# A change to a kernel

A Trainium2 kernel in raw Bass. Each change is traced through the code before it is run; then its result is given, and at the end why.

## The inputs

From the reference program:

~~~python
D_MODEL = 1024
BATCH = 1
SEQ = 1024
DEPTH = 1
N_MIXERS = 4
GROUP_W = D_MODEL // N_MIXERS
D_MIX = N_MIXERS * GROUP_W
NORM_EPS = 1e-6
POOL_WINDOWS = (2, 4, 8, 16)
POOL_CG = GROUP_W // 4
HEAD_DIM = 64
ATT_HEADS = GROUP_W // HEAD_DIM
ATT_KV_HEADS = 2
ATT_WINDOW = 128
ATT_BLOCK = 128
CONV_W = 3
RWKV_HEAD = 64
RWKV_HEADS = GROUP_W // RWKV_HEAD
LORA_W = 32
LORA_A = 32
LORA_V = 32
LORA_G = 64
RWKV_GN_EPS = 64e-5
N_A = GROUP_W
N_B = (ATT_HEADS + 2 * ATT_KV_HEADS) * HEAD_DIM
N_C = 3 * GROUP_W
N_D = 3 * GROUP_W + LORA_W + LORA_A + LORA_G
N_IN = N_A + N_B + N_C + N_D
N_GROUPS = 4
EXP_PER_GROUP = 8
N_EXPERTS = N_GROUPS * EXP_PER_GROUP
TOP_K_IN_GROUP = 2
D_EXPERT = 128
kernel_name = 'hybrid_parallel_heads_hmoe'
~~~

The reference program's inputs, by name, type and shape:

~~~text
x: float32 [1, 1024, 1024]
c: float32 [1, 1024]
w_ada: float32 [1, 1024, 6144]
b_ada: float32 [1, 6144]
norm1_g: float32 [1, 1024]
norm2_g: float32 [1, 1024]
w_in: float32 [1, 1024, 2432]
w_out: float32 [1, 1024, 1024]
pool_w: float32 [1, 4, 64, 64]
pool_scale: float32 [1, 256]
attn_sinks: float32 [1, 4]
conv_w: float32 [1, 3, 256]
rwkv_mu: float32 [1, 896]
rwkv_w0: float32 [1, 256]
rwkv_w2: float32 [1, 32, 256]
rwkv_a0: float32 [1, 256]
rwkv_a2: float32 [1, 32, 256]
rwkv_g2: float32 [1, 64, 256]
rwkv_k_k: float32 [1, 256]
rwkv_k_a: float32 [1, 256]
rwkv_r_k: float32 [1, 256]
rwkv_ln_g: float32 [1, 256]
rwkv_ln_b: float32 [1, 256]
rwkv_v0: float32 [0, 256]
rwkv_v1: float32 [0, 256, 32]
rwkv_v2: float32 [0, 32, 256]
moe_w_grp: float32 [1, 1024, 4]
moe_b_grp: float32 [1, 4]
moe_w_exp: float32 [1, 1024, 32]
moe_b_exp: float32 [1, 32]
moe_w_gate: float32 [1, 32, 1024, 128]
moe_w_up: float32 [1, 32, 1024, 128]
moe_w_down: float32 [1, 32, 128, 1024]
final_g: float32 [1024]
~~~

## The kernel

This version passes the check below. Parts that the changes do not touch are left out, as marked.

~~~python
# ... lines 1 to 4 stand in the diff
F32 = mybir.dt.float32
I32 = mybir.dt.int32
U32 = mybir.dt.uint32
ALU = mybir.AluOpType
ACT = mybir.ActivationFunctionType
AX = mybir.AxisListType
ds = bass.ds
P = 128
D = 1024
T = 1024
KD = D // P
NT = T // P
HD = 64
CH = 64
PAD = 16
TW = T + PAD
EPS = 1e-6
# ... lines 22 to 34 left out
ORDER = [B_Q, B_Q + 1, B_KEY, B_VAL, B_POOL, B_POOL + 1, *range(B_BG, NB), *range(B_R, B_POOL)]
# ... lines 36 to 38 left out
COL_POOL, COL_ATT, COL_CONV, COL_RWKV = 0, 256, 768, 1536
ZB = 7
R_ADA, R_G1, R_G2, R_MU, R_W0, R_A0, R_KK, R_KA, R_RK, R_LNG, R_LNB, R_PS, R_CW, NR = \
# ... lines 42 to 47 stand in the diff
    return (3, 5, 7, 8)[m]
class Chain:
    def __init__(self, eng, sem):
        self.eng, self.sem, self.base, self.n, self.loop = eng, sem, 0, 0, None
    def at(self):
        return self.base + self.n if self.loop is None else self.loop[0] * self.loop[1] + (self.base + self.n)
# ... lines 54 to 56 left out
    def wait(self):
        self.eng.wait_ge(self.sem, self.at())
    def step(self, ins):
        self.note(ins)
        self.wait()
    def enter(self, reg, per):
        self.base, self.n, self.loop = self.base + self.n, 0, (reg, per)
# ... lines 64 to 66 left out
        self.base, self.n, self.loop = self.base + per * turns, 0, None
def build(nc, w, out):
    ctx = ExitStack()
    with ctx:
        def sb(name, shape, dt=F32):
            return ctx.enter_context(nc.sbuf_tensor(name, shape, dt))
        def sem(name):
            return ctx.enter_context(nc.semaphore(name))
        PS = [ctx.enter_context(nc.psum_tensor(f"bank{i}", [P, 512], F32)) for i in range(8)]
        xn2_d = nc.dram_tensor("xn2_d", [T, D], F32, kind="Internal")
        y_d = nc.dram_tensor("y_d", [2 * T, D], F32, kind="Internal")
        REG_P = sb("REG_P", [P, NB * TW])
        REG_W = sb("REG_W", [P, 15360])
        REG_Y = sb("REG_Y", [P, 8192])
# ... lines 81 to 88 left out
        hT, o = area(REG_W, 0, KD, T)
        A_ATT = o
        xsq, o = area(REG_W, o, 2, D)
        xin, _ = area(REG_Y, 0, NT, D)
        A_WIN = 15360 - 2 * KD * P
        win, _ = area(REG_W, A_WIN, 2, KD, P)
        ada, _ = area(REG_P, 0, 4, KD, 512)
# ... lines 96 to 107 left out
        acc, o = area(REG_P, 4 * KD * 512, 4, 512)
# ... lines 109 to 154 left out
        x1, o = area(REG_P, 0, NT, D)
        xn2, o = area(REG_P, o, 2, D)
# ... lines 157 to 163 left out
        for reg, at in places:
# ... lines 165 to 174 left out
        fg, o = area(REG_Y, o, D)
# ... lines 176 to 198 left out
        yab = [area(REG_W, j * 2 * D, 2, D)[0] for j in range(NT - 1)] + [area(REG_P, NT * D, 2, D)[0]]
        ident = sb("ident", [P, P])
        bones = sb("bones", [P, P])
        tri = sb("tri", [P, P])
        ones = sb("ones", [P, P])
# ... lines 204 to 213 left out
        mhalf = sb("mhalf", [P, 8])
        prow = sb("prow", [NR, P])
        pc = sb("pc", [P, NR])
# ... lines 217 to 221 left out
        cc = sb("cc", [P, KD])
        ct = sb("ct", [P, KD])
        mod = sb("mod", [P, 48])
        s1 = sb("s1", [P, KD])
        s2 = sb("s2", [P, KD])
        hp = sb("hp", [P, 8])
        brk = sb("brk", [P, 2, P])
        gtb = sb("gtb", [P, 2, D])
        diag = sb("diag", [P, 2, P])
        b0 = sb("b0", [P, 2])
        ss = sb("ss", [P, 2])
        rs = sb("rs", [P, 2])
        mx = sb("mx", [P, 4])
        nm = sb("nm", [P, 4])
        es = sb("es", [P, 4])
        sm = sb("sm", [P, 4])
        rd = sb("rd", [P, 4])
        nrm = sb("nrm", [P, 8])
        nrp = sb("nrp", [P, 8])
        nrT = sb("nrT", [8, P])
        S = sb("S", [P, 5, 2, HD])
# ... lines 243 to 253 left out
        def mskb():
            return msk[:, :, :].rearrange("p a t -> p (a t)").unsqueeze(1).to_broadcast([P, 4, 2 * CH])
        def identb(n):
            return identq[:, :].unsqueeze(1).to_broadcast([P, n, CH])
        v = {n: w[n] for n in w}
        xd = v["x"].rearrange("b t d -> (b t) d")
# ... lines 260 to 266 stand in the diff
                 "w_go w_tanh w_lora w_th w_tha w_sg w_gg w_L w_exp w_sq w_ss w_nrm w_nrp w_nrt w_nrT w_nrb w_nbu "
                 "w_ops w_tok w_tka w_abp w_ab w_akp w_ak w_bl w_x1 w_xp w_xa w_xta w_t1p w_t1 w_x2p w_x2t w_w1p w_w1 w_uzp w_uz "
                 "w_rgp w_G w_re w_pre w_hp w_S w_yp w_y w_mean w_yc w_bonp w_bon w_yT "
                 "wo_ld xr_ld op_ps op_x1 op_xn op_tp op_ta op_td op_lg op_lgd "
# ... lines 271 to 273 left out
                 "rt_c rt_e1 rt_e2 rt_oh f_go ov_go f_x2 f_o").split()
        s = {n: sem(n) for n in names}
        s_ada = [sem(f"ld_ada{i}") for i in range(4)]
# ... lines 277 to 284 left out
        ada_v = v["w_ada"].rearrange("l (p k) n -> (l p) k n", k=KD)
# ... lines 286 to 291 left out
        def _(sp):
            def row(n, r, k):
                return sp.dma_start(prow[r:r + k, :], v[n])
            sp.dma_start(cc[:, :], v["c"].rearrange("b (p k) -> (b p) k", k=KD)).then_inc(s["ld_c"], 16)
            def load_ada(b):
                sp.dma_start(ada[:, b], ada_v[:, :, b * 512:(b + 1) * 512]).then_inc(s_ada[b], 16)
# ... lines 298 to 314 stand in the diff
                    for n in range(2):
                        c0 = COL_ATT + (b - B_Q + 2 * n) * HD
# ... lines 317 to 331 left out
            sp.wait_ge(s["const_ready"], 1)
# ... lines 333 to 338 left out
            sp.dma_start(sink[:, :], v["attn_sinks"].to_broadcast([P, 4])).then_inc(s["ld_misc"], 16)
            sp.dma_start(rbias[:, 0:GROUPS], v["moe_b_grp"].to_broadcast([P, GROUPS])).then_inc(s["ld_misc"], 16)
            sp.dma_start(rbias[:, GROUPS:], v["moe_b_exp"].to_broadcast([P, E])).then_inc(s["ld_misc"], 16)
            sp.dma_start(wr[:, :, 0:GROUPS], v["moe_w_grp"].rearrange("l (k p) n -> (l p) k n", p=P)).then_inc(s["ld_misc"], 16)
            sp.dma_start(wr[:, :, GROUPS:], v["moe_w_exp"].rearrange("l (k p) n -> (l p) k n", p=P)).then_inc(s["ld_misc"], 16)
            for i in range(2):
                sp.dma_start(gtb[:, i], v["b_ada"][:, (2 + 3 * i) * D:(3 + 3 * i) * D].to_broadcast([P, D])).then_inc(s["ld_misc"], 16)
            sp.wait_ge(s["acc_ready"], 4)
            for i in range(2, NB):
                sp.wait_ge(s["proj_ps"], i - 1)
                load_win(i)
                for h in range(2 * (i - 4), 2 * (i - 4) + 2) if 4 <= i < 12 else ():
                    if h >= 2:
                        sp.wait_ge(s["acb_ready"], h - 1)
                    sp.dma_start(adb[:, h % 2], ada_v[:, :, 2048 + h * 256:2304 + h * 256]).then_inc(s_ada[h % 2], 16)
# ... lines 354 to 357 left out
            for j in range(NT):
                sp.dma_start(x1[:, j], xd[j * P:(j + 1) * P, :]).then_inc(s["xr_ld"], 16)
            def load_expert(u, e, done):
                for dst, src in ((wg, wg_v), (wu, wu_v), (wd, wd_v)):
                    if isinstance(e, int):
                        sp.dma_start(dst[u], src[:, e]).then_inc(done, 16)
                    else:
                        sp.dma_start(dst[u].unsqueeze(1), src[:, ds(e, 1)]).then_inc(done, 16)
            for e in range(5):
                load_expert(e, e, s_w[e])
            for j in range(NT):
                sp.wait_ge(s["op_xn"], j + 1)
                sp.dma_start(xn2_d[j * P:(j + 1) * P, :], xn2[:, j % 2]).then_inc(s_st[j % 2], 16)
# ... lines 371 to 373 left out
            sp.dma_start(fg, v["final_g"].rearrange("(o n) -> o n", o=1).to_broadcast([P, D])).then_inc(s["xr_ld"], 16)
# ... lines 375 to 388 left out
            for j in range(NT):
                for n in range(2):
                    sp.dma_start(yab[j][:, n], y_d[n * T + j * P:n * T + (j + 1) * P, :]).then_inc(s_w[j], 16)
            for j in range(NT):
                sp.wait_ge(s["f_o"], j + 1)
                sp.dma_start(outd[j * P:(j + 1) * P, :], yab[j][:, 0]).then_inc(s_fo, 16)
            sp.wait_ge(s_fo, 16 * NT)
        @block.gpsimd
        def _(gp):
            ch = Chain(gp, s["chain_pool"])
            def keep(o_, in_, pattern, base, cm, op=ALU.is_ge, fill=0.0):
                ch.step(gp.affine_select(out=o_, in_=in_, compare_op=op, fill=fill, base=base, pattern=pattern,
                                         channel_multiplier=cm))
            ch.note(gp.memset(ident[:, :], 0.0))
            ch.note(gp.memset(pw[:, :, :], 0.0))
            ch.note(gp.memset(bones[:, :], 0.0))
            ch.step(gp.memset(ones[:, :], 1.0))
            keep(ident[:, :], ident[:, :], [[-1, P]], 0, 1, ALU.not_equal, 1.0)
            ch.note(gp.memset(bones[0:64, 0:64], 1.0))
            ch.step(gp.memset(bones[64:P, 64:P], 1.0))
            gp.memset(mhalf[:, :], -0.5).then_inc(s["const_ready"], 1)
            gp.wait_ge(s["const_ready"], 1)
# ... lines 411 to 420 stand in the diff
            ch.step(gp.memset(lmf, 0.0))
            for l in range(6):
# ... lines 423 to 427 left out
            for c in range(2):
# ... lines 429 to 431 left out
                ch.step(gp.tensor_copy(identq[rr, :], ident[rr, rr]))
            ch.step(gp.iota(disti, pattern=[[1, 2 * P]], base=-P, channel_multiplier=-1))
# ... lines 434 to 450 left out
            gp.wait_ge(s["sh_ps"], 1)
# ... lines 452 to 458 left out
            for c in range(2):
                u = pT[:, B_POOL + c]
                src, dst, steps = u, pm1, 2 + 2 * c
                for n in range(steps):
# ... lines 463 to 470 left out
                    src, dst = dst, (pm2 if dst is pm1 else pm1)
# ... lines 472 to 487 left out
            def turn(m):
                for l in range(1, 6):
# ... lines 490 to 493 left out
                    gp.tensor_tensor(bl[:, l % 2], ab[:, :, 0, :], lmask[:, l:l + 1, :].to_broadcast([P, 8, CH]), ALU.mult)\
# ... lines 495 to 499 left out
            norm_power(front_norm(0))
            for m in range(TURNS):
# ... lines 502 to 508 stand in the diff
            gp.wait_ge(s_st[0], 16 * NT // 2)
            gp.wait_ge(s_st[1], 16 * NT // 2)
# ... lines 511 to 515 left out
            def pause():
                ch.note(gp.tensor_tensor(junk[:, :], mhalf[:, 0:1], mhalf[:, 0:1], ALU.mult))
# ... lines 518 to 563 left out
                gp.wait_ge(s["ov_sc"], i * 16 + 16)
                gather_overflow(i + (E + 1))
                gp.sem_inc(s["ov_go"], 1)
# ... lines 567 to 573 stand in the diff
                return pe.matmul(o_, l, r, start=start, stop=stop, skip_group_check=True)
            def columns(out_, sums, n):
                for q in range(n):
                    last = mm(out_[:, q:q + 1], sums[:, q * P:(q + 1) * P], ones[:, 0:1])
                return last
# ... lines 579 to 609 stand in the diff
            def shift_columns():
                for b in range(2):
                    pe.wait_ge(s["acc_ready"], b + 3)
                    last = columns(PS[7][:, 4 * b:4 * b + 4], acc[:, b], 4)
                last.then_inc(s["sh_ps"], 1)
            def shifted_out(i):
                pe.wait_ge(s["sh_ready"], 1)
                for k in range(KD):
                    last = mm(PS[6 - i][:, 0:1], win[:, i, k, :], mod[:, M_SH1 + k:M_SH1 + k + 1], k == 0, k == KD - 1)
                last.then_inc(s["proj_ps"], 1)
            def second_block():
                pe.wait_ge(s_win[1], 32)
                for k in range(KD):
# ... lines 623 to 626 left out
                    for h in range(2):
                        last = mm(PS[2 + h][:, :], win[:, 1, k, :], hT[:, k, h * 512:(h + 1) * 512], k == 0, k == KD - 1)
                    last.then_inc(s["proj_k"], 1)
                shifted_out(1)
            def project(par, loads, done, mid=None, shifted=False):
                pe.wait_ge(s_win[par], loads)
                if done is not None:
                    pe.wait_ge(s["proj_act"], done)
                    pe.wait_ge(s["proj_dve"], done)
                for k in range(KD):
# ... lines 637 to 643 stand in the diff
            def scores(nb):
                first = isinstance(nb, int) and nb == 0
                k0 = 1 if first else 0
                ks = slice(nb * P + (PAD - P * (1 - k0)), nb * P + PAD + P) if isinstance(nb, int) else \
# ... lines 648 to 652 left out
                for h in range(4):
                    last = mm(PS[4 + h // 2][:, (h % 2) * 256 + k0 * P:(h % 2) * 256 + 256], qz[:, h, :], pT[:, B_KEY, ks])
# ... lines 655 to 660 left out
            def flip_probs(nb, par, nxt=True):
                k0 = 1 if isinstance(nb, int) and nb == 0 else 0
# ... lines 663 to 670 left out
            def outputs(nb, par):
                k0 = 1 if isinstance(nb, int) and nb == 0 else 0
# ... lines 673 to 700 left out
            def beside(g, u, gates):
# ... lines 702 to 786 left out
            def pairs(left, m, done):
                for n in range(2):
                    for hh in range(2):
                        at = (n * 2 + hh) * P
# ... lines 791 to 801 left out
            def turn(m):
# ... lines 803 to 867 left out
                for n in range(2):
                    for hh in range(2):
                        at = (n * 2 + hh) * HD
# ... lines 871 to 879 left out
                for n in range(2):
                    for hh in range(2):
                        at = (n * 2 + hh) * HD
# ... lines 883 to 892 left out
                for c in range(2):
                    wait("w_G", 2, c + 1)
                    wait("w_re", 2, c + 1)
                    for n in range(2):
                        for h in range(4):
                            i, at = n * 4 + h, (n * 2 + h // 2) * HD
# ... lines 899 to 905 left out
                for n in range(2):
                    for c in range(2):
# ... lines 908 to 910 left out
                        for h in range(4):
                            at = (n * 2 + h // 2) * HD
                            last = mm(PS[2 + c][hb(h), at:at + HD], G[hb(h), n, c, h // 2, :], S[hb(h), i % 5, h // 2, :], False, True)
                        last.then_inc(s["w_hp"], 1)
                        for h in range(4):
                            at = (n * 2 + h // 2) * HD
# ... lines 917 to 943 left out
            for j in range(NT):
                if j + 1 < NT:
                    out_main(j + 1)
                pe.wait_ge(s["op_xn"], j + 1)
# ... lines 948 to 964 left out
            mm(PS[7][:, 256:256 + NT * E], ones[:, :], flat).then_inc(s["rt_pos"], 1)
# ... lines 966 to 1011 left out
        def _(act):
            def fn(o_, i_, f=ACT.Copy, **kw):
                return act.activation(o_, i_, f, **kw)
            act.wait_ge(s["ld_c"], 16)
            fn(ct[:, :], cc[:, :], ACT.Tanh, scale=0.5).then_inc(s["silu_t"], 1)
            def square(j):
# ... lines 1018 to 1040 stand in the diff
                    pT[:, ds(blk, 1), PAD:PAD + 512].rearrange("p o t -> p (o t)")
                if blk is None and i in MIXED:
                    b = ORDER[i]
                    fn(dst, PS[2 * par][:, :], scale=om[:, b:b + 1]).then_inc(s["proj_act"], 1)
                else:
                    fn(dst, PS[2 * par][:, :]).then_inc(s["proj_act"], 1)
            def queries(nb):
                first = isinstance(nb, int) and nb == 0
                k0 = 1 if first else 0
                tok = slice(nb * P + PAD, nb * P + PAD + P) if isinstance(nb, int) else ds(nb * P + PAD, P)
                at = slice(nb * P + PAD - P * (1 - k0), nb * P + PAD + P) if isinstance(nb, int) else ds(nb * P + (PAD - P), 2 * P)
# ... lines 1052 to 1057 left out
                fn(vs[:, k0 * P:], pT[:, B_VAL, at]).then_inc(s["att_q"], 1)
            def values(nb, par):
                k0 = 1 if isinstance(nb, int) and nb == 0 else 0
                act.wait_ge(s["att_vps"], nb + 1)
                fn(vt[:, par, k0:, :], PS[6][:, k0 * P:256].rearrange("p (a b) -> p a b", b=P)).then_inc(s["att_v"], 1)
            def exps(nb, par):
                k0 = 1 if isinstance(nb, int) and nb == 0 else 0
# ... lines 1065 to 1067 left out
                fn(es[:, :], es[:, :], ACT.Exp).then_inc(s["att_p"], 1)
            def flipped(nb):
                k0 = 1 if isinstance(nb, int) and nb == 0 else 0
# ... lines 1071 to 1074 left out
            for i in range(2):
                act.wait_ge(s["b0_ready"], i + 1)
                fn(pT[:, ORDER[i], PAD:PAD + 512], PS[2 * i][:, :], ACT.Identity, bias=b0[:, i:i + 1]).then_inc(s["proj_act"], 1)
# ... lines 1078 to 1099 left out
            for i in range(4):
                c, h = i // 2, i % 2
                act.wait_ge(s["pool_ps"], c + 1)
                fn(yT[:, c, h * 512:(h + 1) * 512], PS[6 + h][:, :], scale=pc[:, R_PS + c:R_PS + c + 1]).then_inc(s["pool_y"], 1)
# ... lines 1104 to 1107 left out
            def squash(m):
# ... lines 1109 to 1115 left out
                fn(lt[64:128, :], z6[64:128, :], ACT.Tanh, scale=0.5).then_inc(s["w_tanh"], 1)
                for p in range(2):
                    last = fn(sq[:, p], pT[:, B_K + p, PAD + m * W2:PAD + (m + 1) * W2], ACT.Square,
                              scale=pc[:, R_KK + p:R_KK + p + 1])
                last.then_inc(s["w_sq"], 1)
            def rates(m):
                for i, (dst, done) in enumerate(((lw, "w_th"), (aa, "w_tha"))):
                    act.wait_ge(s["w_lora"], 3 * m + i + 1)
                    for p in range(2):
                        last = fn(dst[:, p], PS[6 + i][:, p * W2:(p + 1) * W2], ACT.Tanh, scale=0.5,
                                  bias=hp[:, 2 * i + p:2 * i + p + 1])
                    last.then_inc(s[done], 1)
            def out_gate(m):
                act.wait_ge(s["w_lora"], 3 * m + 3)
                fn(gg[:, m % 3].rearrange("p a t -> p (a t)"), PS[7][:, :]).then_inc(s["w_gg"], 1)
            def decays(m):
# ... lines 1132 to 1134 left out
                fn(iP, Lc, ACT.Exp, scale=-1.0).then_inc(s["w_exp"], 1)
            def squares(m):
                act.wait_ge(s["w_yc"], m + 1)
                fn(sqt, yb, ACT.Square).then_inc(s["w_sq"], 1)
            def turn(m):
# ... lines 1140 to 1142 left out
                for i, (dst, bank) in enumerate(((bt, 2), (kt, 3), (vt_, 2))):
                    wait("w_tok", 4, i + 1)
                    fn(dst.rearrange("p n d -> p (n d)"), PS[bank][:, :]).then_inc(s["w_tka"], 1)
                wait("w_tok", 4, 4)
                fn(wk[:, :, 1, :], PS[3][:, :].rearrange("p (i d) -> p i d", d=HD)).then_inc(s["w_tka"], 1)
                for n in range(2):
                    wait("w_xp", 2, n + 1)
                    fn(xx[:, 4 * n:4 * n + 4, :], PS[2 + n][:, 0:256].rearrange("p (h t) -> p h t", h=4)).then_inc(s["w_xa"], 1)
# ... lines 1151 to 1153 left out
                fn(wk[:, :, 0, :], PS[6][:, :].rearrange("p (i d) -> p i d", d=HD)).then_inc(s["w_w1"], 1)
# ... lines 1155 to 1169 left out
                for n in range(2):
                    wait("w_uzp", 2, n + 1)
                    fn(uz[:, 4 * n:4 * n + 4].rearrange("p h a d -> p (h a d)"), PS[n][:, :], scale=-1.0).then_inc(s["w_uz"], 1)
                if more:
                    decays(m + 1)
                for i in range(4):
                    n, c = i // 2, i % 2
                    wait("w_hp", 4, i + 1)
                    for p in range(2):
                        at = (n * 2 + p) * HD
                        last = fn(S[:, (4 * m + i + 1) % 5, p, :], PS[2 + c][:, at:at + HD], scale=pend[:, m % 2, p, i:i + 1])
                    last.then_inc(s["w_S"], 1)
                    if n == 1:
                        wait("w_yp", 2, c + 1)
                        fn(yb.rearrange("p q (n c t) -> p n q c t", n=2, c=2)[:, :, :, c, :],
# ... lines 1185 to 1192 left out
            def modulated(dst, j, count, tr, done, bank=4):
                act.wait_ge(s[tr], count)
                for k in range(4):
                    last = fn(dst[:, k, :], PS[bank][:, k * P:(k + 1) * P], ACT.Identity, scale=s2[:, k:k + 1],
                              bias=mod[:, M_SH2 + k:M_SH2 + k + 1])
# ... lines 1198 to 1204 stand in the diff
            act.wait_ge(s["rt_e1"], 2)
            fn(small["e2"], small["e2"], ACT.Exp).then_inc(s["rt_e2"], 1)
            act.wait_ge(s["rt_n"], 1)
# ... lines 1208 to 1212 left out
            def hidden(e, par, pre="m_", free=True):
# ... lines 1214 to 1216 left out
                fn(th[:, par, :], PS[2 + par][:, 0:P], ACT.Tanh, scale=0.5).then_inc(s[pre + "th"], 1)
# ... lines 1218 to 1223 left out
            n_ov = act.value_load(idy[0:1, 0:1], min_val=1, max_val=OVT)
            with act.Fori(0, n_ov) as i:
                modulated(xt[:, 0], 0, i + (E + 1), "m_tx", "m_xa", 0)
                hidden(i + E, 0, free=False)
            for j in range(NT):
# ... lines 1229 to 1235 stand in the diff
            tt, ts, stt = dve.tensor_tensor, dve.tensor_scalar, dve.scalar_tensor_tensor
            def flat3(ap):
                return ap.rearrange("p a t -> p (a t)")
            dve.wait_ge(s["ld_c"], 16)
# ... lines 1240 to 1277 stand in the diff
            ch.note(ts(hp[:, 0:4], pc[:, R_W0:R_W0 + 4], 0.5, None, ALU.mult))
            ch.note(ts(hp[:, 4:6], pc[:, R_KA:R_KA + 2], 0.5, None, ALU.mult))
            ch.note(ts(hp[:, 6:8], pc[:, R_KA:R_KA + 2], -0.5, 1.0, ALU.mult, ALU.add))
# ... lines 1281 to 1302 stand in the diff
            dve.wait_ge(s["sh_ps"], 1)
            tt(mod[:, 0:8], PS[7][:, 0:8], pc[:, 0:8], ALU.add).then_inc(s["sh_ready"], 1)
# ... lines 1305 to 1311 stand in the diff
            dve.wait_ge(s["sel_ready"], 1)
            dve.reciprocal(rc16[:, :, :], rc16[:, :, :]).then_inc(s["rt_c"], 1)
            def projected(i, par, blk=None):
                dve.wait_ge(s["proj_ps"], i + 1)
                dst = pT[:, ORDER[i], PAD + 512:PAD + 1024] if blk is None else \
                    pT[:, ds(blk, 1), PAD + 512:PAD + 1024].rearrange("p o t -> p (o t)")
                if blk is not None or i not in MIXED:
                    dve.tensor_copy(dst, PS[2 * par + 1][:, :]).then_inc(s["proj_dve"], 1)
                    return
                b = ORDER[i]
                mu = pc[:, R_MU + b:R_MU + b + 1]
                ch.step(ts(dst, PS[2 * par + 1][:, :], om[:, b:b + 1], None, ALU.mult))
# ... lines 1324 to 1326 left out
                stt(hi, PS[2 * par + 1][:, 0:511], mu, hi, ALU.mult, ALU.add).then_inc(s["proj_dve"], 1)
# ... lines 1328 to 1331 left out
            def softmax(nb, par):
                k0 = 1 if isinstance(nb, int) and nb == 0 else 0
# ... lines 1334 to 1342 left out
                ts(nm[:, :], mx[:, :], -1.0, None, ALU.mult).then_inc(s["att_nm"], 1)
# ... lines 1344 to 1349 left out
            def flipped(nb):
                k0 = 1 if isinstance(nb, int) and nb == 0 else 0
# ... lines 1352 to 1354 left out
            dve.wait_ge(s["ss_ready"], NT)
            dve.wait_ge(s["hT_tr"], NT)
# ... lines 1357 to 1360 left out
            for i in range(2):
                dve.wait_ge(s["b0_ready"], i + 1)
                ts(pT[:, ORDER[i], PAD + 512:PAD + 1024], PS[2 * i + 1][:, :], b0[:, i:i + 1], None, ALU.add).then_inc(s["proj_dve"], 1)
# ... lines 1364 to 1366 left out
            def half_blocks(n, loads):
                if not isinstance(n, int) or n >= 1:
                    dve.wait_ge(s["mod2_ps"], n)
                for par in range(2):
                    dve.wait_ge(s_ada[par], loads)
                    summed(acb[:, par], adb[:, par], "acb_ready")
            def gate_columns(n):
                dve.wait_ge(s["mod2_ps"], n + 1)
                dst = gtb[:, n // 6, (n % 2) * 512:(n % 2 + 1) * 512]
                tt(dst, dst, PS[6][:, :], ALU.add).then_inc(s["mod2_ready"], 1)
            def mod_columns(n):
                dve.wait_ge(s["mod2_ps"], n + 1)
                tt(mod[:, ds(n * 4 + 16, 4)], PS[6][:, 0:4], pc[:, ds(n * 4 + 16, 4)], ALU.add).then_inc(s["mod2_ready"], 1)
# ... lines 1380 to 1423 left out
            def sigmoid(m):
                dve.wait_ge(s["w_tanh"], m + 1)
                ts(lt[64:128, :], lt[64:128, :], 0.5, 0.5, ALU.mult, ALU.add).then_inc(s["w_sg"], 1)
# ... lines 1427 to 1463 left out
            def centred(m):
                dve.wait_ge(s["w_mean"], m + 1)
                stt(flat3(yb), PS[5][:, :], -1.0 / HD, flat3(yb), ALU.mult, ALU.add).then_inc(s["w_yc"], 1)
# ... lines 1467 to 1476 left out
            def turn(m):
# ... lines 1478 to 1516 left out
                for c in range(2):
                    wait("w_rgp", 2, c + 1)
                    tt(G[:, :, c].rearrange("p n q d -> p n q d"), PS[2 + c][:, 256:512].rearrange("p (n q d) -> p n q d", n=2, q=2),
                       identq[:, :].unsqueeze(1).unsqueeze(1).to_broadcast([P, 2, 2, CH]), ALU.add).then_inc(s["w_G"], 1)
# ... lines 1521 to 1545 left out
            def modulated(dst, count, tr, done, bank=5):
                dve.wait_ge(s[tr], count)
                for k in range(4, KD):
                    last = ts(dst[:, k, :], PS[bank][:, (k - 4) * P:(k - 3) * P], s2[:, k:k + 1],
                              mod[:, M_SH2 + k:M_SH2 + k + 1], ALU.mult, ALU.add)
                last.then_inc(s[done], 1)
            for j in range(NT):
                dve.wait_ge(s["op_ps"], j + 1)
                if j >= 2:
                    dve.wait_ge(s_st[j % 2], 16 * (j // 2))
                for h in range(2):
                    ch.note(tt(xn2[:, j % 2, h * 512:(h + 1) * 512], PS[2 * (j % 2) + h][:, :], gtb[:, 0, h * 512:(h + 1) * 512],
# ... lines 1558 to 1564 stand in the diff
                dve.wait_ge(s["op_lg"], j + 1)
                tt(lg[:, j], PS[6][:, 0:GROUPS + E], rbias[:, :], ALU.add).then_inc(s["op_lgd"], 1)
            dve.wait_ge(s["op_lgd"], NT)
            q = small
            def b3(ap, n):
                return ap.unsqueeze(2).to_broadcast([P, NT, n])
            def row3(ap, n):
                return ap.unsqueeze(1).to_broadcast([P, NT, n])
            L = lg[:, :, 0:GROUPS]
            X = lg[:, :, GROUPS:]
            def pick(vals, n, top, where, hot):
# ... lines 1576 to 1578 left out
                ch.step(ts(key, key, -64.0, 64.0, ALU.mult, ALU.add))
# ... lines 1580 to 1598 left out
            ch.step(dve.tensor_reduce(q["gp"], rt["gb"], AX.X, ALU.add))
# ... lines 1600 to 1620 left out
            ts(idy[:, 0:1], rt["ci"][:, E - 1:E], 1.0, None, ALU.max).then_inc(s["rt_n"], 1)
            sides = [(rt["oh1"], q["i1"], q["g1"], q["q1"], q["b1"], q["c1"], rt["tmp"]),
                     (rt["oh2"], q["i2"], q["g2"], q["q2"], q["b2"], q["c2"], rt["ky"])]
            def step(f):
                for n, side in enumerate(sides):
                    ch.note(f(n, *side))
                ch.wait()
# ... lines 1628 to 1647 left out
            for c in range(4):
                r = slice(4 * c, 4 * c + 4)
                tt(lanes[:, r], i128.unsqueeze(1).to_broadcast([P, 4, CAP]),
                   tif[:, 1, r].unsqueeze(2).to_broadcast([P, 4, CAP]), ALU.is_equal).then_inc(s["rt_hot"], 1)
# ... lines 1652 to 1666 left out
            def hidden(e, par, pre="m_", free=True):
# ... lines 1668 to 1671 left out
                stt(ac[:, par, :], a1[:, par, :], 0.5, PS[2 + par][:, P:2 * P], ALU.mult, ALU.mult).then_inc(s[pre + "act"], 1)
# ... lines 1673 to 1696 left out
            def sums(j):
                dve.wait_ge(s_w[j], 48 * (E // RING) + 32)
                ch.step(tt(x1[:, j], x1[:, j], yab[j][:, 0], ALU.add))
                tt(x1[:, j], x1[:, j], yab[j][:, 1], ALU.add).then_inc(s["f_x2"], 1)
# ... lines 1701 to 1707 stand in the diff
                dve.wait_ge(s["f_x2"], j + 1)
                stt(yab[j][:, 0], x1[:, j], rs[:, j % 2:j % 2 + 1], fg, ALU.mult, ALU.mult).then_inc(s["f_o"], 1)
_INS = ["x", "c", "w_ada", "b_ada", "norm1_g", "norm2_g", "w_in", "w_out", "pool_w", "pool_scale", "attn_sinks", "conv_w",
        "rwkv_mu", "rwkv_w0", "rwkv_w2", "rwkv_a0", "rwkv_a2", "rwkv_g2", "rwkv_k_k", "rwkv_k_a", "rwkv_r_k", "rwkv_ln_g",
        "rwkv_ln_b", "moe_w_grp", "moe_b_grp", "moe_w_exp", "moe_b_exp", "moe_w_gate", "moe_w_up", "moe_w_down", "final_g"]
def kernel(**inputs):
    import numpy as _np
    import concourse.bacc as _bacc
    from concourse import mybir as _mybir
    from concourse.bass_utils import run_bass_kernel_spmd as _run
# ... lines 1718 to 1723 left out
    out = nc.dram_tensor("out_dram", (1, T, D), F32, kind="ExternalOutput").ap()
# ... lines 1725 to 1727 left out
~~~

## The check

Each version is built for the chip and then run in the instruction-level simulator with its race detector on. The run must end, and the outputs must be finite and agree with the reference within bounds. A version can fail by a data race, a semaphore race, a deadlock, NaN or inf, wrong values, a read of memory that it has not written, or a refusal by the build. The simulator fills memory that was never written with NaN and refuses most reads of bytes that still belong to an earlier tile.

## Change 1, to the kernel above

~~~diff
--- before.py
+++ after.py
@@ -1,4 +1,5 @@
 from contextlib import ExitStack
+import math
 import numpy as np
 import concourse.bass as bass
 from concourse import mybir
@@ -42,6 +43,8 @@
     0, 48, 56, 64, 71, 73, 75, 77, 79, 81, 83, 85, 87, 93
 M_SH1, M_SC1, M_GT1, M_SH2, M_SC2, M_GT2 = 0, 8, 16, 24, 32, 40
 TURNS = NT // 2
+ROOT = 1.0 / math.isqrt(D)
+assert math.isqrt(D) ** 2 == D
 def front_norm(m):
     return (1, 2, 4, 6)[m]
 def tail_norm(m):
@@ -260,7 +263,7 @@
         outd = out.rearrange("b t d -> (b t) d")
         names = ("ld_c ld_prm ld_misc const_ready sel_ready chain_pool chain_dve  "
                  "prm_t prm_ready silu_t mod1_ps mod1_ready mod2_ps mod2_ready "
-                 "ss_ready ms_ready rstd_ready xn_ready hT_tr hT_act hT_dve sh_ps sh_ready b0_ready "
+                 "ss_ready ld_ada3h rstd_ready xn_ready hT_tr hT_lo hT_hi sh_ps sh_ready b0_ready "
                  "proj_k proj_ps proj_act proj_dve pad_ready acc_ready acb_ready "
                  "att_q att_qk att_vps att_v  att_nm att_p att_pn att_tp att_tpa att_tpd att_o att_y "
                  "pool_d pool_ps pool_y conv_y  "
@@ -298,17 +301,18 @@
             def load_x(j):
                 sp.dma_start(xin[:, 2 * j:2 * j + 2], xd[2 * j * P:2 * (j + 1) * P, :].rearrange("(n p) d -> p n d", p=P))                    .then_inc(s_x[j], 16)
             load_x(0)
+            load_x(1)
             load_ada(2)
-            load_x(1)
+            load_x(2)
             rows = [("b_ada", R_ADA, 48), ("norm1_g", R_G1, 8), ("norm2_g", R_G2, 8), ("rwkv_mu", R_MU, 7),
                     ("rwkv_w0", R_W0, 2), ("rwkv_a0", R_A0, 2), ("rwkv_k_k", R_KK, 2), ("rwkv_k_a", R_KA, 2),
                     ("rwkv_r_k", R_RK, 2), ("rwkv_ln_g", R_LNG, 2), ("rwkv_ln_b", R_LNB, 2), ("pool_scale", R_PS, 2)]
             for name, r, k in rows:
                 sp.dma_start(prow[r:r + k, :], v[name].rearrange("l (r n) -> (l r) n", n=P)).then_inc(s["ld_prm"], 16)
             sp.dma_start(prow[R_CW:R_CW + 6, :], v["conv_w"].rearrange("l c (r n) -> (l c r) n", n=P)).then_inc(s["ld_prm"], 16)
-            load_ada(3)
-            load_x(2)
             load_x(3)
+            sp.dma_start(ada[:, 3, 0:4], ada_v[:, 0:4, 3 * 512:4 * 512]).then_inc(s_ada[3], 16)
+            sp.dma_start(ada[:, 3, 4:8], ada_v[:, 4:8, 3 * 512:4 * 512]).then_inc(s["ld_ada3h"], 16)
             def load_win(i):
                 b, u = ORDER[i], i % 2
                 if B_Q <= b < B_KEY:
@@ -411,10 +415,18 @@
             def power(out_, in_, n, ready, done, count):
                 gp.wait_ge(s[ready], count)
                 gp.tensor_tensor(out_, in_, mhalf[:, 0:n], ALU.pow).then_inc(s[done], 1)
-            def rstd(j):
-                power(rs[:, j % 2:j % 2 + 1], ss[:, j % 2:j % 2 + 1], 1, "ms_ready", "rstd_ready", j + 1)
+            def rstd(j, phase):
+                gp.wait_ge(s["ss_ready"], phase * NT + j + 1)
+                sj = ss[:, j % 2:j % 2 + 1]
+                ch.step(gp.tensor_scalar(sj, sj, EPS, None, ALU.add))
+                gp.tensor_tensor(rs[:, j % 2:j % 2 + 1], sj, mhalf[:, 0:1], ALU.pow).then_inc(s["rstd_ready"], 1)
             for j in range(NT):
-                rstd(j)
+                rstd(j, 0)
+                gp.wait_ge(s["rstd_ready"], j + 1)
+                if j >= 2:
+                    gp.wait_ge(s["hT_tr"], j - 1)
+                gp.affine_select(out=diag[:, j % 2], in_=rs[:, j % 2:j % 2 + 1].to_broadcast([P, P]), compare_op=ALU.is_equal,
+                                 fill=0.0, base=0, pattern=[[-1, P]], channel_multiplier=1).then_inc(s["xn_ready"], 1)
             keep(tri[:, :], ones[:, :], [[1, P]], -1, -1)
             keep(mskf[:, 1, :], ones[:, :], [[1, P]], 0, -1)
             ch.step(gp.tensor_copy(mskf[:, 0, :], tri[:, :]))
@@ -502,7 +514,7 @@
                 turn(m)
             norm_power(tail_norm(TURNS - 1))
             for j in range(NT):
-                power(rs[:, j % 2:j % 2 + 1], ss[:, j % 2:j % 2 + 1], 1, "ms_ready", "rstd_ready", NT + j + 1)
+                rstd(j, 1)
             gp.wait_ge(s["op_ps"], NT)
             ch.step(gp.memset(xg, 0.0))
             gp.wait_ge(s["rt_ld"], 1)
@@ -567,7 +579,7 @@
             gp.wait_ge(s_sc[1], 16 * E // 2)
             gp.sem_inc(s["f_go"], 1)
             for j in range(NT):
-                power(rs[:, j % 2:j % 2 + 1], ss[:, j % 2:j % 2 + 1], 1, "ms_ready", "rstd_ready", 2 * NT + j + 1)
+                rstd(j, 2)
         @block.tensor
         def _(pe):
             def mm(o_, l, r, start=True, stop=True):
@@ -579,31 +591,35 @@
             def x_columns(j):
                 pe.wait_ge(s["xn_ready"], j + 1)
                 if j >= 2:
-                    pe.wait_ge(s["hT_act"], j - 1)
-                    pe.wait_ge(s["hT_dve"], j - 1)
+                    pe.wait_ge(s["hT_lo"], j - 1)
+                    pe.wait_ge(s["hT_hi"], j - 1)
                 for k in range(KD):
                     last = mm(PS[2 * (j % 2) + k // 4][:, (k % 4) * P:(k % 4 + 1) * P], xin[:, j, k * P:(k + 1) * P],
                               diag[:, j % 2, :])
                 last.then_inc(s["hT_tr"], 1)
             pe.wait_ge(s["const_ready"], 1)
-            for j in range(4):
+            for j in range(5):
                 x_columns(j)
             pe.wait_ge(s["ld_prm"], 16 * 13)
             pe.transpose(PS[7][:, 0:NR], prow[:, :], ident[0:NR, 0:NR]).then_inc(s["prm_t"], 1)
             pe.wait_ge(s["acc_ready"], 1)
             columns(PS[6][:, 8:12], acc[:, 2], 4)
-            x_columns(4)
-            x_columns(5)
+            for j in range(5, NT):
+                x_columns(j)
+            pe.wait_ge(s["ld_ada3h"], 16)
+            for q in range(4):
+                for k in range(KD - 2, KD):
+                    mm(PS[6][:, 12 + q:13 + q], ada[:, 3, k, q * P:(q + 1) * P], cc[:, k:k + 1], k == KD - 2, False)
             pe.wait_ge(s["acc_ready"], 2)
-            columns(PS[6][:, 12:16], acc[:, 3], 4).then_inc(s["mod1_ps"], 1)
-            x_columns(6)
-            x_columns(7)
+            for q in range(4):
+                last = mm(PS[6][:, 12 + q:13 + q], acc[:, 3, q * P:(q + 1) * P], ones[:, 0:1], False, True)
+            last.then_inc(s["mod1_ps"], 1)
             def first_block():
                 pe.wait_ge(s_win[0], 32)
-                pe.wait_ge(s["hT_act"], NT)
-                pe.wait_ge(s["hT_dve"], NT)
+                pe.wait_ge(s["hT_lo"], NT)
+                pe.wait_ge(s["hT_hi"], NT)
                 for k in range(KD):
-                    pe.wait_ge(s["hT_act" if k % 2 else "hT_dve"], NT + k // 2 + 1)
+                    pe.wait_ge(s["hT_lo" if k % 2 else "hT_hi"], NT + k // 2 + 1)
                     for h in range(2):
                         last = mm(PS[h][:, :], win[:, 0, k, :], hT[:, k, h * 512:(h + 1) * 512], k == 0, k == KD - 1)
                     last.then_inc(s["proj_k"], 1)
@@ -637,7 +653,7 @@
                     if k == KD // 2 and mid is not None:
                         mid()
                     if shifted:
-                        pe.wait_ge(s["hT_act" if k % 2 else "hT_dve"], NT + KD // 2 + k // 2 + 1)
+                        pe.wait_ge(s["hT_lo" if k % 2 else "hT_hi"], NT + KD // 2 + k // 2 + 1)
                     for h in range(2):
                         last = mm(PS[2 * par + h][:, :], win[:, par, k, :], hT[:, k, h * 512:(h + 1) * 512], k == 0, k == KD - 1)
                 last.then_inc(s["proj_ps"], 1)
@@ -1018,23 +1034,27 @@
                 act.wait_ge(s_x[j // 2], 16)
                 if j >= 2:
                     act.wait_ge(s["rstd_ready"], j - 1)
-                fn(xsq[:, j % 2], xin[:, j], ACT.Square, accum_out=ss[:, j % 2:j % 2 + 1]).then_inc(s["ss_ready"], 1)
+                fn(xsq[:, j % 2], xin[:, j], ACT.Square, scale=ROOT, accum_out=ss[:, j % 2:j % 2 + 1]).then_inc(s["ss_ready"], 1)
             square(0)
             square(1)
             for j in range(NT):
                 if j + 2 < NT:
                     square(j + 2)
                 act.wait_ge(s["hT_tr"], j + 1)
-                fn(hT[:, 0:4, j * P:(j + 1) * P], PS[2 * (j % 2)][:, :].rearrange("p (k t) -> p k t", k=4)).then_inc(s["hT_act"], 1)
+                fn(hT[:, 0:4, j * P:(j + 1) * P], PS[2 * (j % 2)][:, :].rearrange("p (k t) -> p k t", k=4)).then_inc(s["hT_lo"], 1)
+                if j >= NT - 2:
+                    act.wait_ge(s["hT_hi"], j)
+                    fn(hT[:, 4:8, j * P:(j + 1) * P], PS[2 * (j % 2) + 1][:, :].rearrange("p (k t) -> p k t", k=4))\
+                        .then_inc(s["hT_hi"], 1)
             act.wait_ge(s["mod1_ready"], 1)
-            act.wait_ge(s["hT_act"], NT)
-            act.wait_ge(s["hT_dve"], NT)
+            act.wait_ge(s["hT_lo"], NT)
+            act.wait_ge(s["hT_hi"], NT)
             for k in range(1, KD, 2):
-                fn(hT[:, k], hT[:, k], scale=s1[:, k:k + 1]).then_inc(s["hT_act"], 1)
+                fn(hT[:, k], hT[:, k], scale=s1[:, k:k + 1]).then_inc(s["hT_lo"], 1)
             act.wait_ge(s["sh_ready"], 1)
             for k in range(1, KD, 2):
                 act.wait_ge(s["proj_k"], KD + k + 1)
-                fn(hT[:, k], hT[:, k], ACT.Identity, bias=mod[:, M_SH1 + k:M_SH1 + k + 1]).then_inc(s["hT_act"], 1)
+                fn(hT[:, k], hT[:, k], ACT.Identity, bias=mod[:, M_SH1 + k:M_SH1 + k + 1]).then_inc(s["hT_lo"], 1)
             def projected(i, par, blk=None):
                 act.wait_ge(s["proj_ps"], i + 1)
                 dst = pT[:, ORDER[i], PAD:PAD + 512] if blk is None else \
@@ -1198,7 +1218,7 @@
                 last.then_inc(s[done], 1)
             for j in range(NT):
                 act.wait_ge(s["op_x1"], j + 1)
-                fn(xn2[:, j % 2], x1[:, j], ACT.Square, accum_out=ss[:, j % 2:j % 2 + 1]).then_inc(s["ss_ready"], 1)
+                fn(xn2[:, j % 2], x1[:, j], ACT.Square, scale=ROOT, accum_out=ss[:, j % 2:j % 2 + 1]).then_inc(s["ss_ready"], 1)
                 modulated(h2T, j, j + 1, "op_tp", "op_ta")
             act.wait_ge(s["rt_e1"], 1)
             fn(rt["gb"], rt["ga"], ACT.Exp).then_inc(s["rt_e2"], 1)
@@ -1229,7 +1249,7 @@
                 act.wait_ge(s["f_x2"], j + 1)
                 if j >= 2:
                     act.wait_ge(s["rstd_ready"], 2 * NT + j - 1)
-                fn(yab[j][:, 1], x1[:, j], ACT.Square, accum_out=ss[:, j % 2:j % 2 + 1]).then_inc(s["ss_ready"], 1)
+                fn(yab[j][:, 1], x1[:, j], ACT.Square, scale=ROOT, accum_out=ss[:, j % 2:j % 2 + 1]).then_inc(s["ss_ready"], 1)
         @block.vector
         def _(dve):
             ch = Chain(dve, s["chain_dve"])
@@ -1240,38 +1260,30 @@
             dve.wait_ge(s["silu_t"], 1)
             ch.step(ts(ct[:, :], ct[:, :], 0.5, 0.5, ALU.mult, ALU.add))
             ch.step(tt(cc[:, :], cc[:, :], ct[:, :], ALU.mult))
-            def mean_square(j, phase):
-                dve.wait_ge(s["ss_ready"], phase * NT + j + 1)
-                ts(ss[:, j % 2:j % 2 + 1], ss[:, j % 2:j % 2 + 1], 1.0 / D, EPS, ALU.mult, ALU.add).then_inc(s["ms_ready"], 1)
-            def scaled(j):
-                mean_square(j, 0)
-                dve.wait_ge(s["rstd_ready"], j + 1)
-                if j >= 2:
-                    dve.wait_ge(s["hT_tr"], j - 1)
-                ts(diag[:, j % 2], ident[:, :], rs[:, j % 2:j % 2 + 1], None, ALU.mult).then_inc(s["xn_ready"], 1)
             def columns(j):
                 dve.wait_ge(s["hT_tr"], j + 1)
                 dve.tensor_copy(hT[:, 4:8, j * P:(j + 1) * P], PS[2 * (j % 2) + 1][:, :].rearrange("p (k t) -> p k t", k=4))\
-                    .then_inc(s["hT_dve"], 1)
-            def summed(dst, src, done, beside=()):
-                ch.step(ts(dst, src[:, 0], cc[:, 0:1], None, ALU.mult))
-                for k in range(1, KD):
-                    for at, f in beside:
-                        if at == k:
-                            f()
-                    last = stt(dst, src[:, k], cc[:, k:k + 1], dst, ALU.mult, ALU.add)
-                    if k < KD - 1:
-                        ch.step(last)
-                last.then_inc(s[done], 1)
-            dve.wait_ge(s["const_ready"], 1)
-            scaled(0)
-            scaled(1)
+                    .then_inc(s["hT_hi"], 1)
+            def summed(dst, src, done, k0=0, k1=KD):
+                for k in range(k0, k1):
+                    if k == 0:
+                        ch.step(ts(dst, src[:, 0], cc[:, 0:1], None, ALU.mult))
+                    else:
+                        last = stt(dst, src[:, k], cc[:, k:k + 1], dst, ALU.mult, ALU.add)
+                        if k < KD - 1:
+                            ch.step(last)
+                        else:
+                            last.then_inc(s[done], 1)
             columns(0)
+            dve.wait_ge(s_ada[2], 16)
+            summed(acc[:, 2], ada[:, 2], "acc_ready", 0, 2)
             columns(1)
-            dve.wait_ge(s_ada[2], 16)
-            summed(acc[:, 2], ada[:, 2], "acc_ready", [(4, lambda: scaled(2)), (6, lambda: scaled(3))])
+            summed(acc[:, 2], ada[:, 2], "acc_ready", 2, 4)
             columns(2)
+            summed(acc[:, 2], ada[:, 2], "acc_ready", 4, 6)
             columns(3)
+            summed(acc[:, 2], ada[:, 2], "acc_ready", 6, 8)
+            columns(4)
             dve.wait_ge(s["prm_t"], 1)
             dve.tensor_copy(pc[:, :], PS[7][:, 0:NR]).then_inc(s["prm_ready"], 1)
             dve.wait_ge(s["prm_ready"], 1)
@@ -1281,22 +1293,20 @@
             ch.note(ts(om[:, :], pc[:, R_MU:R_MU + ZB], -1.0, 1.0, ALU.mult, ALU.add))
             for p in range(2):
                 ch.note(ts(brk[:, p, :], bones[:, :], pc[:, R_RK + p:R_RK + p + 1], None, ALU.mult))
+            columns(5)
             dve.wait_ge(s_ada[3], 16)
-            summed(acc[:, 3], ada[:, 3], "acc_ready", [(4, lambda: scaled(4)), (6, lambda: scaled(5))])
-            columns(4)
-            columns(5)
-            scaled(6)
-            scaled(7)
-            columns(6)
+            summed(acc[:, 3], ada[:, 3], "acc_ready", 0, 4)
+            dve.wait_ge(s["ld_ada3h"], 16)
+            summed(acc[:, 3], ada[:, 3], "acc_ready", 4, 5)
+            stt(acc[:, 3], ada[:, 3, 5], cc[:, 5:6], acc[:, 3], ALU.mult, ALU.add).then_inc(s["acc_ready"], 1)
             dve.wait_ge(s["mod1_ps"], 1)
             ch.step(tt(mod[:, 8:16], PS[6][:, 8:16], pc[:, 8:16], ALU.add))
             stt(s1[:, :], mod[:, M_SC1:M_SC1 + 8], 1.0, pc[:, R_G1:R_G1 + 8], ALU.add, ALU.mult).then_inc(s["mod1_ready"], 1)
-            columns(7)
             dve.wait_ge(s["mod1_ready"], 1)
-            dve.wait_ge(s["hT_act"], NT)
-            dve.wait_ge(s["hT_dve"], NT)
+            dve.wait_ge(s["hT_lo"], NT)
+            dve.wait_ge(s["hT_hi"], NT)
             for k in range(0, KD, 2):
-                ts(hT[:, k], hT[:, k], s1[:, k:k + 1], None, ALU.mult).then_inc(s["hT_dve"], 1)
+                ts(hT[:, k], hT[:, k], s1[:, k:k + 1], None, ALU.mult).then_inc(s["hT_hi"], 1)
             for b in range(2):
                 dve.wait_ge(s_ada[b], 16)
                 summed(acc[:, b], ada[:, b], "acc_ready")
@@ -1305,7 +1315,7 @@
             dve.wait_ge(s["sh_ready"], 1)
             for k in range(0, KD, 2):
                 dve.wait_ge(s["proj_k"], KD + k + 1)
-                ts(hT[:, k], hT[:, k], mod[:, M_SH1 + k:M_SH1 + k + 1], None, ALU.add).then_inc(s["hT_dve"], 1)
+                ts(hT[:, k], hT[:, k], mod[:, M_SH1 + k:M_SH1 + k + 1], None, ALU.add).then_inc(s["hT_hi"], 1)
             for n in range(2):
                 dve.wait_ge(s["proj_ps"], n + 1)
                 dve.tensor_copy(b0[:, n:n + 1], PS[6 - n][:, 0:1]).then_inc(s["b0_ready"], 1)
@@ -1558,7 +1568,6 @@
                                ALU.mult))
                 ch.wait()
                 tt(x1[:, j], x1[:, j], xn2[:, j % 2], ALU.add).then_inc(s["op_x1"], 1)
-                mean_square(j, 1)
                 dve.wait_ge(s["rstd_ready"], NT + j + 1)
                 ts(xn2[:, j % 2], x1[:, j], rs[:, j % 2:j % 2 + 1], None, ALU.mult).then_inc(s["op_xn"], 1)
                 modulated(h2T, j + 1, "op_tp", "op_td")
@@ -1701,7 +1710,6 @@
             sums(0)
             sums(1)
             for j in range(NT):
-                mean_square(j, 2)
                 if j + 2 < NT:
                     sums(j + 2)
                 dve.wait_ge(s["rstd_ready"], 2 * NT + j + 1)
~~~

### Trace

1. The diff, hunk by hunk.
- Header: `math` and `ROOT = 1/32` are added.
- Names: `ms_ready` goes and `ld_ada3h` comes. `hT_act/hT_dve` become `hT_lo/hT_hi`.
- sync: the `load_x` order changes. `ada[:, 3]` is loaded as k 0..3 on `s_ada[3]` and k 4..7 on `ld_ada3h`.
- gpsimd: `rstd(j, phase)` adds EPS in `ss` and writes `rs`. `affine_select` builds `diag`. Phases 1 and 2 call `rstd`.
- PE: `x_columns` is reordered. PS[6] columns 12..15 get k = 6, 7 directly, then the sums of `acc[:, 3]`.
- ACT: Square takes `scale=ROOT`. ACT copies the upper halves of `hT` for j = 6, 7.
- DVE: `mean_square` and `scaled` go, `summed` is split, and `acc[:, 3]` ends at k = 5.
- DVE: `mean_square(j, 1)` and `mean_square(j, 2)` are removed.

2. Arithmetic. Square of x/32, summed over 1024 elements, is the mean square. EPS is then added and the power -0.5 taken, the same quantity as before. `math.isqrt(1024)` is 32, so the assertion holds.

3. `ss` slots, phase 0. `square(2)` waits `rstd_ready >= 1`, incremented by the pow that read slot 0. `square(7)` waits for 6, which is pow(5), slot 1. Within gpsimd, `ch.step` puts a completion wait between the EPS add and the pow. Closed.

4. `diag` and `rs`, phase 0. Before `affine_select(j)` gpsimd waits `rstd_ready >= j + 1`. For j = 2 it also waits `hT_tr >= 1`, PE's last read of diag slot 0; for j = 7, `hT_tr >= 6`. The pattern gives p - col, equality keeps `rs`, and the rest becomes 0, which is the scaled identity. `rs` slot 0 is read by `affine_select(0)` and rewritten by pow(2). In between, gpsimd waits on the chain increments of later gpsimd instructions and handles the same partitions. No other engine reads `rs` in this phase. Closed.

5. Does the removed `dve.wait_ge(s["const_ready"], 1)` uncover the read of `bones`? DVE first waits `hT_tr`. PE gave that after `const_ready`, and the memset carrying `const_ready` comes after a chain wait for `bones`. Closed.

6. `hT_hi` has two incrementing engines. DVE gives 1..6 through `columns(0..5)`. ACT waits `hT_hi >= 6` at j = 6 before its own copy, and >= 7 at j = 7. Increments above 8 come from DVE after `hT_hi >= NT`. The values stay ordered. The buffers are PS[1] at j = 6 and PS[3] at j = 7. ACT reads them after `hT_tr` 7 and 8, and DVE's reads there ended by `hT_hi` 6. Closed.

7. Possible cycle? PE x_columns(4) needs `hT_lo/hi >= 3`: lo given by ACT's copies, hi by DVE `columns(0..2)` before and between parts of `summed(acc 2)`. `acc_ready` 1 comes before `columns(4)`. x_columns(5) needs hi 4, x_columns(6) needs 5 and x_columns(7) needs 6. DVE gives `columns(5)` after `hT_tr` 6, before touching `acc 3`. ACT gives the rest. DVE then waits `mod1_ps`, for which PE needs only `acc_ready` 2 and loads. No cycle.

8. `ada[:, 3]` and `cc`. DVE k 0..3 follows `s_ada[3]`, and k 4, 5 follow `ld_ada3h`. PE's k 6, 7 follow `ld_ada3h >= 16`. `cc` is final because PE already waited `acc_ready >= 1`. Together k 0..7 are each covered once. Closed.

9. Do the PS[6] groups survive each other? For q = 0, k = 6 starts with `start=True` and k = 7 accumulates into column 12. For q = 1, `mm(PS[6][:, 13:14], ..., True, False)` starts in the same bank and all four quadrants. The Trainium skill's PSUM page states that a starting matmul clears the written-bits of the whole 2 KiB bank over the quadrants it writes, keeping the data. So the bit of column 12 is clear after q = 1, column 13 after q = 2, and column 14 after q = 3. Only column 15 keeps its bit.

10. The later `mm(PS[6][:, 12 + q:13 + q], acc[:, 3, ...], ones[:, 0:1], False, True)` does not start. At q = 0 the bit is clear, so it overwrites, and the k = 6, 7 part is lost. The same holds for q = 1 and 2. Only q = 3 adds. `mod[:, 12:15]` therefore lacks a quarter of its terms, and `s1` is wrong for those hT blocks. This yields finite but wrong numbers, seen only by comparison at the end. Columns 8..11 were complete and keep their data.

11. Phase 1 without `mean_square(j, 1)`. DVE reads `rs[j % 2]` for `xn2`, and pow(j + 2) writes that slot. pow(2) needs `ss_ready` from ACT's Square 2, which needs `op_x1 >= 3`. DVE issues that after the `rs` reads of j = 0 and 1, with chain waits between. The ACT scratch write to `xn2` precedes DVE's overwrite through `ss_ready`, then `rstd_ready`. Closed.

12. Phase 2 without `mean_square(j, 2)`. DVE runs sums(0), sums(1); then at j = 0 sums(2), wait `rstd_ready >= 17`, wait `f_x2 >= 1`, and `stt(yab[0][:, 0], x1[:, 0], rs[:, 0:1], ...)`. Then come j = 1 with sums(3) and `rs[:, 1:2]`, and j = 2 with sums(4). Formerly the `ms_ready` increment for j = 2 was issued by DVE after stt(0) and stt(1), and gpsimd waited on it before rewriting `rs` slot 0. Does anything replace it?

13. gpsimd `rstd(2, 2)` waits `ss_ready >= 19`. ACT's Square for j = 2 waits `f_x2 >= 3` and `rstd_ready >= 17`. `f_x2` 3 is given by sums(2), before stt(0) on DVE. `rstd_ready` 17 is given by gpsimd itself. Neither depends on stt(0). `f_o`, which stt increments, is awaited only by sync in the printed lines. So gpsimd's pow(2) write to `rs[:, 0:1]` and DVE's stt(0) read are unordered.

14. Middle and last trips: pow(5) needs `f_x2` 6, given in DVE's trip 3 before stt(3), which reads slot 1. pow(7) needs `f_x2` 8, given by sums(7) in trip 5 before stt(5), slot 1 again. The hole recurs for j = 0..5. stt would usually finish during the 1024-element Square, but time is not an order. `ss` itself remains safe through ACT's `rstd_ready` wait.

15. Weighing. Two faults stand. The PS[6] bits give certain wrong values, visible only in the final comparison. The `rs` slot race exists on every schedule as a missing order, and the race detector would report it during the run, before outputs are compared. The forecast is a data race, with wrong values as the nearest alternative.

Verdict before the run: it fails with a data race (chance of passing: 3 in 100).

### Result

The version failed with a data race.

~~~text
RaceCondition: Single-core race (core 0)
WRITE(rs) without proper synchronization with prior op READ(rs) which is DVE instruction #995, but this WRITE is only synchronized with DVE instructions through #994.
Prior Instruction I-8424 : DVE TensorScalarPtr wait:S[f_x2]>=1 out=[dt.float32@REG_W_set:[[15360, 128], [1, 1024]]] in=[dt.float32@REG_P_set:[[19760, 128], [1, 1024]], dt.float32@rs_set:[[2, 128], [1, 1]], dt.float32@REG_Y_set+6912:[[8192, 128], [1, 1024]]] op0=AluOpType.mult reverse0=False op1=AluOpType.mult reverse1=False apply_transpose=False is_tensor_scalar_addr=False is_scalar_tensor_tensor=True is_tensor_tensor_scan=False negate_second_output=False  update:S[f_o]++1
Current Instruction I-1113 :  PL TensorTensor wait:S[chain_pool]>=R[Pool_tmp_1110] out=[dt.float32@rs_set:[[2, 128], [1, 1]]] in=[dt.float32@ss_set:[[2, 128], [1, 1]], dt.float32@mhalf_set:[[8, 128], [1, 1]]] op=AluOpType.pow  update:S[rstd_ready]++1
~~~

## Trying a fix

Step 13 found it: the unsynchronized WRITE(rs) is Pool's I-1113, the pow, and the prior READ is DVE #995, I-8424 on S[f_x2]>=1, stt(0); Pool is ordered only through #994. Pool must await f_o. Steps 9 and 10 hold too: only the first partial matmul may start.

~~~diff
--- before.py
+++ after.py
@@ -580,4 +580,6 @@
             gp.sem_inc(s["f_go"], 1)
             for j in range(NT):
+                if j >= 2:
+                    gp.wait_ge(s["f_o"], j - 1)
                 rstd(j, 2)
         @block.tensor
@@ -610,5 +612,5 @@
             for q in range(4):
                 for k in range(KD - 2, KD):
-                    mm(PS[6][:, 12 + q:13 + q], ada[:, 3, k, q * P:(q + 1) * P], cc[:, k:k + 1], k == KD - 2, False)
+                    mm(PS[6][:, 12 + q:13 + q], ada[:, 3, k, q * P:(q + 1) * P], cc[:, k:k + 1], q == 0 and k == KD - 2, False)
             pe.wait_ge(s["acc_ready"], 2)
             for q in range(4):
~~~

Before pow(j), gpsimd now waits for stt(j - 2), the last reader of that rs slot; stt(0) needs only pow(0) and sums(0..2), so no cycle arises, and DVE raises f_o in queue order. In PS[6] one start clears the bank; each k = 6 product then overwrites its clear column and k = 7 and the acc sum add. The remaining risk is a further value fault that the race hid, which looks small. Chance of passing: 90 in 100.

The patched version passed the check.

The pass confirms that a gpsimd wait on `f_o` orders each rewrite of an `rs` slot in phase 2 from j = 2 on after the slot's last reader; the patched version was not run on a chip. The patch cures the race; the EPS add in `ss` now waits too, though only the pow needs it. The PS[6] edit follows the written-bits rule, but no run tested that hunk alone.

## Why change 1 failed

The deciding rule comes from the code and the message: reuse of a slot by another engine than its last reader needs a wait that covers that reader. Before the change, DVE issued `mean_square(j, 2)` after the stt of j - 2, and Pool waited for its `ms_ready` increment. On a chip the engines are independent, so the order is truly missing; whether the pow ever overtakes the stt, past a 1024-element Square, is unclear (not run).

The trace in hindsight. The forecast was right. Steps 12 and 13 decided it, and both hold: the removed `ms_ready` increment, and a wait on `ss_ready` that leads only to `sums(2)`.

The second fault, steps 9 and 10, was never shown by a run of its own, since the race ended the first run before the outputs were compared. By the Trainium skill's PSUM page each start on columns 13 to 15 clears the bits of the earlier columns, so columns 12 to 14 would lose k = 6 and 7. The patched version starts only once there and agrees with the reference, which fits that reading without proving it.

To carry over. When a small step moves from one engine to another and its semaphore is deleted, list every slot whose reuse that increment ordered, and check that some remaining wait still covers the last reader, especially where a loop issues its later inputs ahead of that read.
